# A change to a kernel

A Trainium2 kernel in raw Bass. Each change is traced through the code before it is run; then its result is given, and at the end why.

## The inputs

From the reference program:

~~~python
D_MODEL = 1024
BATCH = 1
SEQ = 512
DEPTH = 2
HEAD_DIM = 64
GRID_W = 64
NA_HEADS = 4
NA_WIN_ROWS = 8
NA_WIN_COLS = 16
DIL_HEADS = 6
DIL_PATTERNS = ((128, 1), (512, 4), (2048, 16))
DIL_Q_BLOCK = 128
CONV_CH = 384
CONV_WIDTH = 31
ROPE_THETA = 10000.0
NORM_EPS = 1e-6
NEG_INF = -1e30
NA_W = NA_HEADS * HEAD_DIM
DIL_W = DIL_HEADS * HEAD_DIM
D_MIX = NA_W + DIL_W + CONV_CH
D_IN = 4 * NA_W + 4 * DIL_W + 3 * CONV_CH
kernel_name = "hybrid_na_dilated_conformer_block"
_drawn_inputs = setup_inputs
def setup_inputs(seed: int = 0) -> dict:
    key = jax.random.key(seed)
    ks = jax.random.split(key, 13)
    f32 = jnp.float32
    x = jax.random.normal(ks[0], (BATCH, SEQ, D_MODEL), f32)
    norm_g = 1.0 + 0.01 * jax.random.normal(ks[1], (DEPTH, D_MODEL), f32)
    w_in = jax.random.normal(ks[2], (DEPTH, D_MODEL, D_IN), f32) * D_MODEL ** -0.5
    na_rpb = 0.02 * jax.random.normal(ks[3], (DEPTH, NA_HEADS, 2 * NA_WIN_ROWS - 1, 2 * NA_WIN_COLS - 1), f32)
    conv_w = jax.random.normal(ks[4], (DEPTH, CONV_WIDTH, CONV_CH), f32) * CONV_WIDTH ** -0.5
    conv_b = 0.01 * jax.random.normal(ks[5], (DEPTH, CONV_CH), f32)
    conv_ln_g = 1.0 + 0.01 * jax.random.normal(ks[6], (DEPTH, CONV_CH), f32)
    conv_ln_b = 0.01 * jax.random.normal(ks[7], (DEPTH, CONV_CH), f32)
    pw_w = jax.random.normal(ks[8], (DEPTH, CONV_CH, CONV_CH), f32) * CONV_CH ** -0.5
    pw_b = 0.01 * jax.random.normal(ks[9], (DEPTH, CONV_CH), f32)
    w_out = jax.random.normal(ks[10], (DEPTH, D_MIX, D_MODEL), f32) * D_MIX ** -0.5
    final_g = 1.0 + 0.01 * jax.random.normal(ks[11], (D_MODEL,), f32)
    return {"x": x, "norm_g": norm_g, "w_in": w_in, "na_rpb": na_rpb, "conv_w": conv_w,
            "conv_b": conv_b, "conv_ln_g": conv_ln_g, "conv_ln_b": conv_ln_b, "pw_w": pw_w,
            "pw_b": pw_b, "w_out": w_out, "final_g": final_g}
def setup_inputs(seed=0):
    import zlib
    import numpy as np
    out = dict(_drawn_inputs(seed))
    spreads = {}
    factors = {'norm_g': 8.0,
     'na_rpb': 8.0,
     'conv_b': 8.0,
     'conv_ln_g': 8.0,
     'conv_ln_b': 8.0,
     'pw_b': 8.0,
     'final_g': 5.652}
    for name, (base, spread) in spreads.items():
        noise = np.random.default_rng([zlib.crc32(name.encode()), seed]).standard_normal(out[name].shape)
        drawn = base * np.exp(spread * noise) if base else spread * noise
        out[name] = __import__('jax').numpy.asarray(drawn.astype(out[name].dtype))
    for name, factor in factors.items():
        out[name] = (out[name] * factor).astype(out[name].dtype)
    return out
~~~

## The kernel

This version passes the check below. Parts that the changes do not touch are left out, as marked.

~~~python
from contextlib import ExitStack
import numpy as np
import concourse.bass as bass
from concourse import mybir
F32 = mybir.dt.float32
F32R = mybir.dt.float32r
ALU = mybir.AluOpType
ACT = mybir.ActivationFunctionType
P = 128
SEQ = 512
D = 1024
DEPTH = 2
GRID_W = 64
ROWS = SEQ // GRID_W
HD = 64
NA_HEADS, DIL_HEADS = 4, 6
# ... lines 17 to 23 left out
KD = D // P
CT = CONV_CH // P
QT = SEQ // P
IN_TILES = [("cb", 0), ("bq", 0), ("ca", 0), ("bk", 0), ("cb", 1), ("ca", 1), ("bq", 1), ("cb", 2), ("bk", 1),
# ... lines 28 to 32 left out
PART_AT = {"aq": 0, "ak": 256, "av": 512, "ag": 768, "bq": 1024, "bk": 1408, "bv": 1792, "bg": 2176,
           "ca": 2560, "cb": 2944, "cg": 3328}
N_IN = len(IN_TILES)
PRE = 9
N_CH = N_IN + CT + KD
SPL = 5
# ... lines 39 to 42 left out
assert N_CH % SPL == 0
def by_engines(c):
    return c < PRE
PAIRS = 5
DPAIRS = DIL_HEADS // 2
UPP = 8
UNITS = PAIRS * UPP
LAG = 2
PROBS = LAG + 2
# ... lines 52 to 58 stand in the diff
BLK = 32
NA_STEP = P // 2
NA_BLOCKS = (SEQ - P) // NA_STEP + 1
NEG_TILE = 896
PREP = 8 + CT * TAPS + 4 * CT
P_G, P_W, P_B = 0, 8, 8 + CT * TAPS
P_LG, P_LB, P_PB = P_B + CT, P_B + 2 * CT, P_B + 3 * CT
TOGETHER = 2
PARTS = [(0, 0, 2), (1, 0, 2), (0, 2, 5), (1, 2, 5), (0, 5, KD), (1, 5, KD), (2, 0, KD // 2), (2, KD // 2, KD)]
FIRST = 3
# ... lines 69 to 75 stand in the diff
COL_HALF, BC_HALF = (5, 2), (6, 3)
X_LATE = 6
Y_BEFORE_W = 6
LN_SUM, LN_MEAN, LN_COL, LN_BC, LN_SILU = 24, 25, 28, 30, 31
def taps_in(c=None, n=None):
    if c is not None:
        if c < IN_TILES.index(("ca", 0)):
            return 0
# ... lines 84 to 87 left out
def unit(n):
    return n // UPP, n % 2, (n % UPP) // 2
def build(nc, xT, w_in, w_pw, w_out, prm, gfin, nabias, lncnt, rope, out):
    with ExitStack() as ctx:
# ... lines 92 to 95 left out
        def sem(name):
            return ctx.enter_context(nc.semaphore(name))
        x = sb("x", [P, KD, SEQ])
        act_hi = sb("act_hi", [P, KD, SEQ], F32R)
        act_lo = sb("act_lo", [P, KD, SEQ], F32R)
        y = sb("y", [P, KD, SEQ])
        w_hi = sb("w_hi", [P, SPL, KD, P], F32R)
        w_lo = sb("w_lo", [P, SPL, KD, P], F32R)
        q_hi = sb("q_hi", [P, 2, SEQ], F32R)
        q_lo = sb("q_lo", [P, 2, SEQ], F32R)
        k_hi = sb("k_hi", [P, 2, SEQ], F32R)
        k_lo = sb("k_lo", [P, 2, SEQ], F32R)
        v = sb("v", [P, 2, 4, NA_BLOCKS * BLK])
# ... lines 109 to 114 stand in the diff
        u = ub[:, 0:CT * (SEQ + 2 * HALO)].rearrange("p (j t) -> p j t", j=CT)
        acc2 = ub[:, CT * (SEQ + 2 * HALO):]
        s_hi = sb("s_hi", [P, CT, SEQ], F32R)
        s_lo = sb("s_lo", [P, CT, SEQ], F32R)
        th = sb("th", [P, SEQ])
        prob = sb("prob", [P, PROBS, SEQ])
        pT = sb("pT", [P, 2, QT, SEQ])
        raw = pT[:, :, :, :].rearrange("p r a (b t) -> p (r a b) t", t=P).rearrange("p (r k) t -> p r k t", r=RAW)
        bias = sb("bias", [P, 2, NKEY])
# ... lines 124 to 145 left out
        tp = bank("tp")
# ... lines 147 to 166 left out
        xhi_ready = sem("xhi_ready")
        xlo_ready = sem("xlo_ready")
        yhi_ready = sem("yhi_ready")
        ylo_ready = sem("ylo_ready")
        tile_done = sem("tile_done")
        act_used = sem("act_used")
# ... lines 173 to 180 left out
        conv_step = sem("conv_step")
        t2_ready = sem("t2_ready")
        zc_ready = sem("zc_ready")
        qk_hi = sem("qk_hi")
        qlo_ready = sem("qlo_ready")
        klo_ready = sem("klo_ready")
        s_ready = sem("s_ready")
        m_ready = sem("m_ready")
# ... lines 189 to 194 stand in the diff
        pair_final = sem("pair_final")
        th_ready = sem("th_ready")
        th_used = sem("th_used")
        hn_ready = sem("hn_ready")
        shi_ready = sem("shi_ready")
        slo_ready = sem("slo_ready")
        dve_own = sem("dve_own")
        v_blocks = sem("v_blocks")
# ... lines 203 to 220 left out
        ROPES = 2 * DPAIRS
# ... lines 222 to 225 left out
        ACC0 = N_CH + 2
        def chunk_src(l, c):
            if c < N_IN:
                return w_in[l, c], KD
            if c < N_IN + CT:
                return w_pw[l, c - N_IN], CT
            return w_out[l, c - N_IN - CT], KD
        def landed(l, c):
            return 16 * sum(not by_engines(d % N_CH) for d in range(c % SPL, N_CH * l + c + 1, SPL))
        def nth(l, c):
            return sum(by_engines(d % N_CH) == by_engines(c) for d in range(N_CH * l + c + 1))
# ... lines 237 to 243 left out
        def rows_of(c):
            return CT if N_IN <= c < N_IN + CT else KD
        def follows(l, c):
            l, c = (l, c) if c < N_CH else (l + 1, c - N_CH)
            return (l, c) if l < DEPTH else None
# ... lines 249 to 255 left out
        def emptied(l, c):
            return ACC0 + N_CH * l + c + 1
        def x_tile(l, k):
            return emptied(l - 1, N_IN + CT + k)
        def bank_of(c):
            return sc[c % 2] if c in (2, 3) else acc[c % 2]
        def v_tile(g):
            return IN_TILES.index(("bv", g) if g < DPAIRS else ("av", g - DPAIRS))
        def rope_of(c):
            kind, j = IN_TILES[c]
            return 2 * j + (kind == "bk") if kind in ("bq", "bk") else None
        def qk_of(c):
            kind, j = IN_TILES[c]
            return (j + (kind[0] == "a") * DPAIRS, kind[1] == "k") if kind[1] in "qk" else None
        def hi_at(c):
            if IN_TILES[c][0][0] == "a":
                return 2 * (c - PRE) + 2
            return 2 * (c - PRE) + (6 if c < PRE else 4)
        HI_AT = {hi_at(c): qk_of(c) for c, t in enumerate(IN_TILES) if t[0][1] in "qk"}
        def sum_at(c):
            return c + (2 if c < PRE else 1)
        SUM_AT = {sum_at(c): c for c, t in enumerate(IN_TILES) if t[0] in ("bq", "bk")}
        def tile_at(n):
# ... lines 279 to 284 stand in the diff
        QUADS = P // BLK
# ... lines 286 to 291 stand in the diff
        def v_buf(g):
            return zs if g == 1 else vB[:, :]
        def v_blocked(g):
            if g < DPAIRS:
                return v_buf(g).rearrange("p (j m t) -> p m j t", j=QUADS, t=BLK)
            return v_buf(g).rearrange("p (z m t) -> p m z t", z=2, t=BLK)
        def v_uses(l, g):
            return (2 if g % 2 else 3) * l + g // 2 + 1
        def na_block(b, half):
# ... lines 301 to 306 stand in the diff
        def row_x(a, half):
            return x_turned(half).rearrange("p i (k a t) -> p k a i t", a=QT, t=BLK)[:, :, a, :, :]
        def by_tile(t):
            return t.rearrange("p (k i t) -> p k i t", i=QUADS, t=BLK)
        res = pT[:, :, :, :].rearrange("p h k t -> p (h k) t")
        block = ctx.enter_context(nc.Block())
        @block.sync
        def _(sp):
            def load(l, c):
                m = nth(l, c) - 1
                if l and c < RAW:
                    sp.wait_ge(tile_done, N_CH * (l - 1) + N_IN + CT + c + 1)
                elif RAW <= m < RAW + FIRST:
                    sp.wait_ge(part_lo, part_with(m - RAW, KD - 1))
                elif m >= RAW + FIRST:
                    sp.wait_ge(lo_ready, m - RAW + 1 - FIRST)
                sp.dma_start(raw[:, m % RAW, :, :], w_in[l, c]).then_inc(raw_in[m % RAW], 16)
# ... lines 324 to 327 left out
            def load_part(i):
                c, part = part_of(i)
                sp.dma_start(raw[:, c, part, :], w_in[0, c][:, part, :]).then_inc(part_in[i], 16)
            def swap(l, r):
                sp.wait_ge(acc_free, emptied(l, IN_TILES.index(("bk" if r % 2 else "bq", r // 2))))
                for h in range(4):
                    o = 32 * (h ^ 1)
                    sp.dma_start(zsw[32 * h:32 * h + 32, :], zs[o:o + 32, :]).then_inc(swap_in, 16)
            def store_v(l, g):
                sp.wait_ge(v_blocks, PAIRS * l + g + 1)
                sp.dma_start(v_way[l, g], v_buf(g)).then_inc(v_stored, 16)
            def load_v(l, g):
                sp.wait_ge(v_stored, 16 * (PAIRS * l + g + 1))
                if PAIRS * l + g >= 2:
                    sp.wait_ge(pv_done, PAIRS * l + max(g - 1, 0))
                for j in range(QUADS):
                    to = v[BLK * j:BLK * (j + 1), g % 2]
                    if g < DPAIRS:
                        to, t = to[:, :, 0:BLK * QT], quadrant(v_way[l, g], j)
                    else:
                        first = BLK * (j // 2)
# ... lines 349 to 354 stand in the diff
            def load_x(half):
                sp.wait_ge(x_stored, 16 * (half + 1))
                for j in range(QUADS):
                    sp.dma_start(x_turned(half)[BLK * j:BLK * (j + 1)], quadrant(x_way[half], j)).then_inc(x_moved, 16)
            def load_bias(l, un):
                b = un - DUNITS
                sp.wait_ge(m_ready, UNITS * l + (un - 1 if b >= 2 else DUNITS - 4))
                sp.dma_start(bias[:, b % 2, :], nabias[l, b]).then_inc(bias_in[b % 2], 16)
            for i, (first, end) in enumerate(X_GROUPS):
# ... lines 364 to 366 left out
                sp.dma_start(x[:, first:end, :], xT[:, first:end, :]).then_inc(x_in[i], 16)
            for pt in PARTS_AT[KD]:
                load_part(pt)
            sp.dma_start(cs[:, :, :], rope).then_inc(const_in, 16)
            load(0, 3)
            sp.dma_start(cnt[:, :], lncnt).then_inc(const_in, 16)
            for c in range(RAW, RAW_AHEAD):
                load(0, c)
            for l in range(DEPTH):
# ... lines 376 to 379 left out
                if l == LAST:
                    sp.dma_start(gf[:, :], gfin).then_inc(gf_in, 16)
                for n in range(UNITS):
                    c, ends = tile_at(n)
                    if ends and (r := rope_of(c)) is not None:
                        swap(l, r)
                    if n == DUNITS - 4:
                        load_bias(l, DUNITS)
# ... lines 388 to 393 stand in the diff
                        load_v(l, V_LOADS[n])
                    if l == LAST and n in X_STORES:
# ... lines 396 to 401 stand in the diff
                if l + 1 < DEPTH:
                    sp.wait_ge(ylo_ready, KD * (l + 1))
                    sp.dma_start(par[:, :], prm[l + 1]).then_inc(par_in, 16)
                for c in range(N_IN, N_CH):
                    load_next(l, c)
            for a in range(QT):
                sp.wait_ge(res_act, a + 1)
                sp.wait_ge(res_dve, a + 1)
                sp.dma_start(out[a, :, :], res[:, 2 * a:2 * a + 2, :]).then_inc(out_in, 16)
            sp.wait_ge(out_in, 16 * QT)
        @block.tensor
        def _(pe):
            def products(c, a_hi, a_lo, first=0, end=None, order=None, ready=None, used=None):
                slot, to, K = c % SPL, bank_of(c), rows_of(c)
                end = K if end is None else end
                for i in range(first, end):
                    k = i if order is None else order[i]
                    if ready is not None:
                        pe.wait_ge(ready[0], ready[1] + i + 1)
                    nc.tensor.matmul(to[:, :], w_hi[:, slot, k, :], a_hi[:, k, :], start=i == 0, stop=False)
                    nc.tensor.matmul(to[:, :], w_lo[:, slot, k, :], a_hi[:, k, :], start=False, stop=False)
                    last = nc.tensor.matmul(to[:, :], w_hi[:, slot, k, :], a_lo[:, k, :], start=False, stop=i == K - 1)
                    if i == K - 1:
                        last.then_inc(tile_done, 1)
                    elif used is not None:
                        last.then_inc(used, 1)
            def open_tile(l, c):
                if l == 0 and c < FIRST:
                    pe.wait_ge(part_lo, part_with(c, 0))
                elif by_engines(c):
                    pe.wait_ge(lo_ready, nth_split(l, c))
                else:
                    pe.wait_ge(wlo_in[(N_CH * l + c) % SPL], landed(l, c))
                if c in (2, 3):
                    if l:
                        pe.wait_ge(m_ready, UNITS * l)
                else:
                    pe.wait_ge(acc_free, emptied(l, c - (4 if c in (4, 5) else 2)))
            def in_tile(l, c, first=0, end=KD, ready=None):
                if first == 0:
                    open_tile(l, c)
                elif l == 0 and c < FIRST:
                    pe.wait_ge(part_lo, part_with(c, first))
                products(c, act_hi, act_lo, first, end, order=X_ORDER[l], ready=ready)
            def first_products(i):
                for c in range(TOGETHER):
                    to, part = bank_of(c), part_with(c, i)
                    pe.wait_ge(part_hi, part)
                    pe.wait_ge(xhi_ready, i + 1)
                    nc.tensor.matmul(to[:, :], w_hi[:, c, i, :], act_hi[:, i, :], start=i == 0, stop=False)
                    pe.wait_ge(part_lo, part)
                    nc.tensor.matmul(to[:, :], w_lo[:, c, i, :], act_hi[:, i, :], start=False, stop=False)
                    pe.wait_ge(xlo_ready, i + 1)
                    last = nc.tensor.matmul(to[:, :], w_hi[:, c, i, :], act_lo[:, i, :], start=False, stop=i == KD - 1)
                    if i == KD - 1:
                        last.then_inc(tile_done, 1)
            def row_products(half, kps):
# ... lines 459 to 465 stand in the diff
                for i, a in ([(i, a) for a in range(QT) for i in ks] if ks[-1] == KD - 1 else
                             [(i, a) for i in ks for a in range(QT)]):
                    if half == 0:
                        pe.wait_ge(ylo_ready, KD * LAST + i + 1)
                    c, w = OUT0 + KD // 2 * half + i // 2, slice(QT * (i % 2), QT * (i % 2 + 1))
                    slot = c % SPL
                    if a == 0 and i % 2 == 0:
                        pe.wait_ge(wlo_in[slot], landed(LAST, c))
                    to, rows, k = ROW_BANKS[half][a], slice(a * P, (a + 1) * P), K_ORDER[i]
                    nc.tensor.matmul(to[:, :], act_hi[:, k, rows], w_hi[:, slot, w, :], start=i == 0, stop=False)
                    nc.tensor.matmul(to[:, :], act_hi[:, k, rows], w_lo[:, slot, w, :], start=False, stop=False)
                    last = nc.tensor.matmul(to[:, :], act_lo[:, k, rows], w_hi[:, slot, w, :], start=False,
# ... lines 478 to 482 left out
            def take_misc(l, k):
                pe.wait_ge(misc_free, MISC_L * l + k)
                if PAIRS * l + PAIRS_BEFORE[k]:
                    pe.wait_ge(pair_final, PAIRS * l + PAIRS_BEFORE[k])
# ... lines 487 to 500 left out
            def scores(l, n):
                g, _, b = unit(n)
                if n % UPP == 0:
                    pe.wait_ge(qlo_ready, PAIRS * l + g + 1)
                    pe.wait_ge(klo_ready, PAIRS * l + g + 1)
                if n:
                    pe.wait_ge(m_ready, UNITS * l + n)
                for b in range(b, b + 2):
                    first, w = (0, SEQ) if g < DPAIRS else (ROWS * NA_LO[b], NKEY)
                    for i, (q, k) in enumerate(((q_hi, k_hi), (q_lo, k_hi), (q_hi, k_lo))):
                        for h in range(2):
                            own = slice(HD * h, HD * (h + 1))
                            last = nc.tensor.matmul(sc[2 * (b % 2) + h][:, 0:w], q[own, g % 2, b * P:(b + 1) * P],
                                                    k[own, g % 2, first:first + w], start=i == 0, stop=i == 2)
                            if i == 2:
                                last.then_inc(s_ready, 1)
# ... lines 517 to 533 stand in the diff
                    pe.wait_ge(pair_final, PAIRS * l + g)
                if g < DPAIRS:
                    for k in range(QT):
                        for i in range(QUADS):
                            last = nc.tensor.matmul(ob[BLK * i:BLK * (i + 1), :], v_of(g, i, k),
                                                    pT[:, BLK * i // HD, k, :], start=k == 0, stop=k == QT - 1)
                else:
                    for b in range(QT):
                        for half in range(2):
# ... lines 543 to 549 stand in the diff
                take_misc(l, MISC_MEAN)
                pe.wait_ge(add_done, ADD_L * l + LN_ADDS)
                nc.tensor.matmul(misc[:, :], mean_w[:, :], ssq[:, :], start=True, stop=True).then_inc(misc_ready, 1)
            pe.wait_ge(consts, 5)
            for _ in range(WARM):
                nc.tensor.matmul(misc[:, 0:P], ones[:, :], ident[:, :], start=True, stop=True)
            for l in range(DEPTH):
                if l == 0:
                    pe.wait_ge(acc_free, emptied(0, -2))
                    for i in range(KD):
                        first_products(i)
                else:
                    in_tile(l, 0, ready=(xlo_ready, KD * l))
# ... lines 563 to 567 left out
                        norm_bc(l, MISC_BC, 2 * l + 1)
                scores(l, 0)
                for n in range(SLOTS):
                    if n < UNITS:
                        in_tile(l, tile_at(n)[0], n % 2 * KD // 2, (n % 2 + 1) * KD // 2)
                        if n + 1 < UNITS and (n + 1) % 4 == 0:
                            scores(l, n + 1)
                    else:
                        c = N_IN + n - UNITS
# ... lines 577 to 585 stand in the diff
                    if n == LN_COL:
# ... lines 587 to 601 stand in the diff
        def _(act):
            def negate(l, c):
                K = rows_of(c)
                act.wait_ge(whi_in[c % SPL], landed(l, c))
                nc.scalar.activation(w_lo[:, c % SPL, 0:K, :], w_hi[:, c % SPL, 0:K, :].bitcast(F32), ACT.Copy,
                                     scale=-1.0).then_inc(neg_ready, 1)
            def split_hi(l, c):
                m = nth(l, c) - 1
                if N_CH * l + c >= SPL:
                    act.wait_ge(tile_done, N_CH * l + c - SPL + 1)
# ... lines 612 to 622 left out
            def first_squares(i):
                nc.scalar.activation(y[:, i, :], x[:, X_ORDER[0][i], :], ACT.Square).then_inc(sq_ready, 1)
# ... lines 625 to 635 left out
            def x_hi(l, i):
                k = X_ORDER[l][i]
                x_there(l, k)
                if l:
                    if i < KD - 1:
                        act.wait_ge(act_used, (KD - 1) * (l - 1) + i + 1)
                    else:
                        act.wait_ge(tile_done, N_CH * l)
                nc.scalar.activation(act_hi[:, k, :], x[:, k, :], ACT.Copy,
# ... lines 645 to 649 left out
            def exps(l, n):
                w = SEQ if n < DUNITS else NKEY
                act.wait_ge(m_ready, UNITS * l + n + 1)
                nc.scalar.activation(prob[:, n % PROBS, 0:w], prob[:, n % PROBS, 0:w], ACT.Exp, scale=-1.0,
                                     bias=nmx[:, n % 4:n % 4 + 1],
                                     accum_out=den[:, n % 4:n % 4 + 1]).then_inc(e_ready, 1)
            def norm(l, n):
                w = SEQ if n < DUNITS else NKEY
                act.wait_ge(r_ready, UNITS * l + n + 1)
                nc.scalar.activation(prob[:, n % PROBS, 0:w], prob[:, n % PROBS, 0:w], ACT.Copy,
                                     scale=rden[:, n % 4:n % 4 + 1]).then_inc(p_ready, 1)
            def qk_split(l, g, is_k):
                if g < DPAIRS:
                    act.wait_ge(zc_ready, ROPES * l + 2 * g + is_k + 1)
                else:
                    act.wait_ge(acc_free, emptied(l, IN_TILES.index(("ak" if is_k else "aq", g - DPAIRS))))
# ... lines 666 to 677 stand in the diff
                if i == 0:
                    act.wait_ge(tile_done, N_CH * l + N_IN)
                if k >= KD - CT:
                    act.wait_ge(acc_free, emptied(l, N_IN + k - (KD - CT)))
                else:
                    act.wait_ge(pair_final, PAIRS * l + Y_OF_PAIR.index(k) + 1)
                nc.scalar.activation(act_hi[:, k, :], y[:, k, :], ACT.Copy).then_inc(yhi_ready, 1)
            def row_squares(a, half):
# ... lines 686 to 693 left out
            def load_first(to, src, done):
                act.dma_start(to, src).then_inc(done, 16)
# ... lines 696 to 704 left out
            for l in range(DEPTH):
# ... lines 706 to 719 left out
                    squares(l, KD - 1, KD - 1)
                for c in range(PRE):
                    split_next(l, c)
                    kind, j = IN_TILES[c]
                    if kind == "cb":
                        mid = u[:, j, HALO:HALO + SEQ]
                        act.wait_ge(acc_free, emptied(l, c))
                        nc.scalar.activation(mid, mid, ACT.Tanh).then_inc(cbt_ready, 1)
# ... lines 728 to 734 stand in the diff
                    if 0 < n <= UNITS:
                        norm(l, n - 1)
                    if n < UNITS:
                        if n % 2 == 0:
                            split_next(l, tile_at(n)[0])
                    elif n < SLOTS - 1:
                        split_next(l, N_IN + n - UNITS)
                    if n and n in HI_AT:
# ... lines 743 to 755 left out
                    if n and n % 2 == 0 and n <= UNITS:
                        c = tile_at(n - 1)[0]
                        kind, j = IN_TILES[c]
                        if kind in Y_OF_GATE:
                            act.wait_ge(acc_free, emptied(l, c))
                            tanh(l, (kind, j), y[:, Y_OF_GATE[kind] + j, :])
                    if n >= UNITS:
                        y_hi(l, n - UNITS)
                for i in range(SLOTS - UNITS, KD):
                    y_hi(l, i)
                    if i == Y_BEFORE_W - 1:
                        split_next(l, N_IN + CT - 1)
                for c in range(N_IN + CT, N_CH):
                    split_next(l, c)
                    if c > N_IN + CT and l < LAST:
                        k = c - (N_IN + CT) - 1
# ... lines 772 to 780 left out
        def _(pool):
            def load_hi(l, c):
                src, K = chunk_src(l, c)
                if N_CH * l + c >= SPL:
                    pool.wait_ge(tile_done, N_CH * l + c - SPL + 1)
# ... lines 786 to 818 left out
            for l in range(DEPTH):
# ... lines 820 to 847 left out
                for c in range(N_IN, N_CH):
                    hi_next(l, c)
                    lo_next(l, c)
                    if c >= N_IN + CT + 2 and l < LAST:
                        add_squares(l + 1, c - (N_IN + CT) - 1)
# ... lines 853 to 857 left out
        def _(dve):
# ... lines 859 to 880 left out
            def empty_tile(l, c):
                kind, j = IN_TILES[c]
                dve.wait_ge(tile_done, N_CH * l + c + 1)
                if kind == "cb":
                    scaled(u[:, j, HALO:HALO + SEQ], c, 0.5).then_inc(acc_free, 1)
                elif kind == "ca":
# ... lines 887 to 893 left out
                elif kind in ("bq", "bk"):
                    scaled(zs, c, HD ** -0.5 if kind == "bq" else 1.0).then_inc(acc_free, 1)
                    dve.wait_ge(acc_free, emptied(l, c))
                    is_k = kind == "bk"
                    if PAIRS * l + j:
                        dve.wait_ge(klo_ready if is_k else qlo_ready, PAIRS * l + j)
                    nc.vector.tensor_tensor(zc[:, int(is_k), :], zs, cs[:, 0, :], ALU.mult).then_inc(dve_own, 1)
                    own[0] += 1
                elif kind in ("bv", "av"):
                    g = j if kind == "bv" else DPAIRS + j
                    if PAIRS * l + g:
                        dve.wait_ge(v_blocks, PAIRS * l + g)
                    (scaled if kind == "bv" else scaled_by_column)(vT[:, :], c, 1.0).then_inc(acc_free, 1)
                    dve.wait_ge(acc_free, emptied(l, c))
                    before = {0: (l - 1, PAIRS - 1), 2: (l, 0), 3: (l, 2), 4: (l, 3)}.get(g)
                    if before is not None and before[0] >= 0:
                        dve.wait_ge(v_stored, 16 * (PAIRS * before[0] + before[1] + 1))
                    nc.vector.transpose(v_blocked(g), vT[:, :].rearrange("p (m j t) -> p m j t", m=v_blocked(g).shape[1],
                                                                         t=BLK)).then_inc(v_blocks, 1)
                elif kind == "aq":
                    def by_block(a):
                        return a.rearrange("p (r b c) -> p r b c", b=QT, r=ROWS)
                    dve.wait_ge(qlo_ready, PAIRS * l + DPAIRS + j)
# ... lines 917 to 919 left out
                elif kind == "ak":
                    dve.wait_ge(klo_ready, PAIRS * l + DPAIRS + j)
                    scaled_by_column(zc[:, 1, :], c, HD ** -0.5).then_inc(acc_free, 1)
                else:
                    scaled(y[:, Y_OF_GATE[kind] + j, :], c, 0.5).then_inc(acc_free, 1)
# ... lines 925 to 929 left out
            def split_lo(l, g, is_k):
                dve.wait_ge(qk_hi, 2 * (PAIRS * l + g) + is_k + 1)
# ... lines 932 to 934 left out
            def turn_blocks(half):
                if half == 0:
                    dve.wait_ge(conv_step, STEPS * DEPTH)
                else:
                    dve.wait_ge(x_stored, 16)
                to = ub[:, 0:KD // 2 * SEQ].rearrange("p (j k a t) -> p k a j t", j=QUADS, k=KD // 2, t=BLK)
                for k in range(*X_TILES[half]):
                    nc.vector.transpose(to[:, k - X_TILES[half][0]], x[:, k, :].rearrange("p (a j t) -> p a j t", a=QT, t=BLK))\
                        .then_inc(x_blocks, 1)
            def conv_taps(l, first, count):
                for i in range(first, min(first + count, STEPS)):
# ... lines 946 to 955 left out
                    elif t == 1:
                        ins = nc.vector.tensor_scalar(dst, src, w, None, ALU.mult)
                    elif t < TAPS:
                        ins = nc.vector.scalar_tensor_tensor(out=dst, in0=src, scalar=w, in1=dst, op0=ALU.mult,
                                                             op1=ALU.add)
                    else:
                        a = y[:, KD - CT + j, :]
                        ins = nc.vector.tensor_tensor(a, a, acc2[:, :], ALU.add)
                    ins.then_inc(conv_step, 1)
# ... lines 965 to 972 stand in the diff
                    w, i = NKEY, n - DUNITS
                    dve.wait_ge(bias_in[i % 2], 16 * (UPP * l + i // 2 + 1))
                    add = bias[:, i % 2, :]
# ... lines 976 to 981 stand in the diff
            def silu(l, key, t):
                dve.wait_ge(th_ready, TH_L * l + TH_SEQ.index(key) + 1)
                nc.vector.scalar_tensor_tensor(out=t, in0=th[:, :], scalar=1.0, in1=t, op0=ALU.add,
                                               op1=ALU.mult).then_inc(th_used, 1)
            def gated(l, g):
                dve.wait_ge(pv_done, PAIRS * l + g + 1)
                gate = ("bg", g) if g < DPAIRS else ("ag", g - DPAIRS)
                dve.wait_ge(th_used, TH_L * l + TH_SEQ.index(gate) + 1)
                t = y[:, Y_OF_PAIR[g], :]
                if g < DPAIRS:
                    ins = nc.vector.tensor_tensor(t, ob[:, :], t, ALU.mult)
                else:
                    t = t.rearrange("p (r b c) -> p r b c", b=QT, r=ROWS)
                    o = ob[:, :].rearrange("p (b r c) -> p r b c", b=QT, r=ROWS)
                    ins = nc.vector.tensor_tensor(t, o, t, ALU.mult)
                ins.then_inc(pair_final, 1)
            def pointwise(l, j):
                dve.wait_ge(tile_done, N_CH * l + N_IN + j + 1)
                dve.wait_ge(th_used, TH_L * l + TH_SEQ.index(("cg", j)) + 1)
                t = y[:, KD - CT + j, :]
                nc.vector.scalar_tensor_tensor(out=t, in0=acc[(N_IN + j) % 2][:, :],
                                               scalar=par[:, P_PB + j:P_PB + j + 1], in1=t, op0=ALU.add,
                                               op1=ALU.mult).then_inc(acc_free, 1)
            def y_lo(l, i):
                k = K_ORDER[i]
                dve.wait_ge(yhi_ready, KD * l + i + 1)
                nc.vector.tensor_tensor(act_lo[:, k, :], y[:, k, :], act_hi[:, k, :], ALU.subtract)\
                    .then_inc(ylo_ready, 1)
            def add_product(l, k):
                c = N_IN + CT + k
                dve.wait_ge(tile_done, N_CH * l + c + 1)
# ... lines 1013 to 1033 left out
            def first_sums(to, i, sums):
# ... lines 1035 to 1037 left out
                nc.vector.tensor_tensor(ssq[:, :] if i == KD // 2 and to == 0 else y[:, to, :], y[:, to, :], y[:, i, :],
                                        ALU.add).then_inc(add_done, 1)
            def x_lo(l, i):
                k = X_ORDER[l][i]
                dve.wait_ge(xhi_ready, KD * l + i + 1)
                nc.vector.scalar_tensor_tensor(out=act_lo[:, k, :], in0=x[:, k, :],
                                               scalar=par[:, P_G + k:P_G + k + 1], in1=act_hi[:, k, :],
# ... lines 1045 to 1048 left out
            for l in range(DEPTH):
# ... lines 1050 to 1058 left out
                if l == 0:
                    for pt in PARTS_AT[KD]:
                        part_split(pt)
                    for to, i, sums in SUMS:
                        first_sums(to, i, sums)
# ... lines 1064 to 1076 left out
                    if c in SUM_AT:
                        rotated(l, rope_of(SUM_AT[c]))
                    empty_tile(l, c)
                    conv_taps(l, taps, taps_in(c=c))
                    taps += taps_in(c=c)
                    weights_next(l, c)
                for n in range(SLOTS):
                    if n < UNITS and n % 2 == 0:
                        maxima(l, n)
# ... lines 1086 to 1093 stand in the diff
                        nc.vector.tensor_tensor(s_lo[:, j - 1, :], y[:, KD - CT + j - 1, :], s_hi[:, j - 1, :],
                                                ALU.subtract).then_inc(slo_ready, 1)
                    if phase == 1 and 0 <= j < CT:
                        silu(l, ("ln", j), y[:, KD - CT + j, :])
                    if n and n % 2 == 1:
                        c = tile_at(n - 2)[0] if 2 <= n <= UNITS + 1 else 0
                        if n >= 2 and IN_TILES[c][0] in Y_OF_GATE:
                            kind, j = IN_TILES[c]
                            silu(l, (kind, j), y[:, Y_OF_GATE[kind] + j, :])
# ... lines 1103 to 1136 left out
                for i in range(CT - 1, KD):
                    if K_ORDER[i] == Y_OF_PAIR[PAIRS - 1]:
                        gated(l, PAIRS - 1)
# ... lines 1140 to 1143 left out
                for k in range(KD - 1):
                    weights_next(l, N_IN + CT + k)
                    add_product(l, k)
                weights_next(l, N_CH - 1)
# ... lines 1148 to 1159 left out
            dve.wait_ge(x_moved, MOVED * len(X_TILES))
            dve.wait_ge(tile_done, N_CH * LAST + OUT0 + KD // 2)
# ... lines 1162 to 1181 left out
def by_rows(a):
    a = a.reshape(KD, P, 2, D // 2)[K_ORDER]
# ... lines 1184 to 1190 left out
def rope_table():
    half = HD // 2
    ang = np.arange(SEQ)[None, :] * 10000.0 ** (-np.arange(half) * 2.0 / HD)[:, None]
# ... lines 1194 to 1196 left out
def na_bias(rpb):
# ... lines 1198 to 1209 left out
    full = full.reshape(L, NA_HEADS // 2, 2, QT, P, NKEY).transpose(0, 1, 3, 2, 4, 5)
    return np.ascontiguousarray(full.reshape(L, 2 * UPP, P, NKEY))
def kernel(x, norm_g, w_in, na_rpb, conv_w, conv_b, conv_ln_g, conv_ln_b, pw_w, pw_b, w_out, final_g):
# ... lines 1213 to 1216 left out
    def tiles(a):
        return a.reshape(DEPTH, -1, P).transpose(0, 2, 1)
    order = [PART_AT[kind] // P + j for kind, j in IN_TILES]
    taps = conv_w.transpose(0, 2, 1).reshape(DEPTH, CT, P, TAPS).transpose(0, 2, 1, 3).reshape(DEPTH, P, CT * TAPS)
    arrays = {
        "xT": x[0].T.reshape(KD, P, SEQ).transpose(1, 0, 2),
        "w_in": by_partition(w_in)[:, order],
# ... lines 1224 to 1233 left out
    aps = [nc.dram_tensor(k, a.shape, mybir.dt.from_np(a.dtype), kind="ExternalInput").ap() for k, a in arrays.items()]
    aps.append(nc.dram_tensor("out", (QT, P, D), F32, kind="ExternalOutput").ap())
# ... lines 1236 to 1238 left out
~~~

## The check

Each version is built for the chip and then run in the instruction-level simulator with its race detector on. The run must end, and the outputs must be finite and agree with the reference within bounds. A version can fail by a data race, a semaphore race, a deadlock, NaN or inf, wrong values, a read of memory that it has not written, or a refusal by the build. The simulator fills memory that was never written with NaN and refuses most reads of bytes that still belong to an earlier tile. The race detector takes semaphore waits and drains, with what follows from them, as order. Queue order serves between TensorE's matmuls and transposes, except in the row-tile case below; on another engine it does not order a compute instruction's write after an earlier compute instruction's read, whatever the distance. It also counts as data races, when nothing orders them, two engines on one PSUM bank and 32-partition quadrant, reads included; two matmuls from different row tiles of one tiling mode into one bank and quadrant; and two Pool instructions in which different Q7 cores both read or both write the same 16 partitions, the cores being counted from each operand's start partition. A wait on an engine's compute instruction covers its earlier compute instructions. Most reads of SBUF or PSUM bytes last written under another tensor's name are refused, padding included.

## Change 1, to the kernel above

~~~diff
--- before.py
+++ after.py
@@ -52,7 +52,7 @@
 SLOTS = UNITS + LAG + 1
 DUNITS = DPAIRS * UPP
 Y_OF_PAIR = [2, 3, 4, 0, 1]
-K_ORDER = [2, 3, 4, 0, 5, 6, 1, 7]
+K_ORDER = [2, 3, 4, 0, 5, 6, 7, 1]
 NAW = 32
 NA_LO = [0, 8, 24, 32]
 NKEY = ROWS * NAW
@@ -69,7 +69,7 @@
 ON_SCALAR = 1
 PARTS_AT = {0: [0], 1: [1], 2: [2, 3], 5: [4, 5], KD: [6, 7]}
 X_GROUPS = [(0, 1), (1, 2), (2, 3), (3, 5), (5, 6), (6, 8)]
-X_ORDER = [list(range(KD))] + [K_ORDER] * (DEPTH - 1)
+X_ORDER = [list(range(KD))] + [[2, 3, 4, 0, 5, 6, 1, 7]] * (DEPTH - 1)
 WARM = 10
 EARLY = RAW_AHEAD
 SUMS = [(0, 1, 0), (2, 3, 0), (4, 5, 0), (0, 2, 2), (6, 7, 0), (4, 6, 5), (0, 4, 6)]
@@ -109,6 +109,7 @@
         vT = sb("vT", [P, SEQ])
         vB = sb("vB", [P, SEQ])
         v_way = nc.dram_tensor("v_way", (DEPTH, PAIRS, P, SEQ), F32, kind="Internal").ap()
+        p_way = nc.dram_tensor("p_way", (DEPTH, UNITS - DUNITS, P, NKEY), F32, kind="Internal").ap()
         x_way = nc.dram_tensor("x_way", (2, P, KD // 2 * SEQ), F32, kind="Internal").ap()
         zc = sb("zc", [P, 2, SEQ])
         ub = sb("ub", [P, CT * (SEQ + 2 * HALO) + SEQ])
@@ -189,6 +190,9 @@
         e_ready = sem("e_ready")
         r_ready = sem("r_ready")
         p_ready = sem("p_ready")
+        p_blocks = sem("p_blocks")
+        p_stored = sem("p_stored")
+        p_moved = [sem(f"p_moved{i}") for i in range(PAIRS - DPAIRS)]
         t_ready = sem("t_ready")
         pt_ready = sem("pt_ready")
         pv_done = sem("pv_done")
@@ -279,6 +283,7 @@
             return PRE + n // 2, n % 2 == 1
         ROW_BANKS = [tuple(sc), (acc[0], acc[1], tp, misc)]
         ROW_PARTS = [(0, [0]), (0, [1]), (0, [2]), (0, [3]), (1, [0]), (1, [1]), (1, [2, 3])]
+        LAST_PAIR = ROW_PARTS[3]
         LAST = DEPTH - 1
         OUT0 = N_IN + CT
         ROOTS = 2 * DEPTH
@@ -286,6 +291,9 @@
         MOVED = 16 * QUADS
         V_STORES = {4: 0, 12: 1, 16: 2, 23: 3, 31: 4}
         V_LOADS = {5: 0, 13: 1, 17: 2, 24: 3, 32: 4}
+        P_STORES = {DUNITS + LAG + 1 + 2 * s: s for s in range((UNITS - DUNITS) // 2 - 1)}
+        P_LOADS = {30: 0, 34: 1, 38: 2}
+        PV_LOCAL = 38
         X_TILES = [(0, KD // 2), (KD // 2, KD)]
         X_BLOCKS = {33: 0}
         X_STORES, X_LOADS = {37: 0}, {39: 0}
@@ -301,6 +309,9 @@
             return ROWS * NA_LO[b] // NA_STEP + 2 * half
         def quadrant(t, j):
             return t.rearrange("(i p) (j c) -> j p i c", p=BLK, j=QUADS)[j]
+        def local(u):
+            flat = pT[:, :, :, :].rearrange("p r a t -> p (r a t)")
+            return flat[:, NKEY * u:NKEY * (u + 1)].rearrange("p (i h t) -> p i h t", i=QUADS, t=BLK)
         def x_turned(half):
             first, end = X_TILES[half]
             return x[:, first:end, :].rearrange("p k t -> p (k t)").rearrange("p (i b) -> p i b", i=QUADS)
@@ -349,6 +360,19 @@
                         t = v_way[l, g].rearrange("(i p) (z c) -> z p i c", p=BLK, z=2)[j % 2]
                         t = t[:, :, first:first + BLK * NA_BLOCKS]
                     sp.dma_start(to, t).then_inc(v_moved[g % 2], 16)
+            def store_p(l, s):
+                sp.wait_ge(p_blocks, (UNITS - DUNITS) * l + 2 * s + 2)
+                at = 2 * s % PROBS
+                sp.dma_start(p_way[l, 2 * s:2 * s + 2].rearrange("u p c -> p u c"),
+                             prob[:, at:at + 2, NKEY:]).then_inc(p_stored, 16)
+            def load_p(l, q):
+                sp.wait_ge(p_stored, 16 * ((UNITS - DUNITS) // 2 * l + 2 * q + 2))
+                sp.wait_ge(pv_done, PAIRS * l + DPAIRS)
+                flat = pT[:, :, :, :].rearrange("p r a t -> p (r a t)")
+                t = p_way[l, 4 * q:4 * q + 4].rearrange("u (i p) (j c) -> j p (u i) c", p=BLK, j=QUADS)
+                for j in range(QUADS):
+                    to = flat[BLK * j:BLK * (j + 1), 4 * NKEY * q:4 * NKEY * (q + 1)]
+                    sp.dma_start(to.rearrange("p (b c) -> p b c", b=4 * QUADS), t[j]).then_inc(p_moved[q // 2], 16)
             def store_x(half):
                 sp.wait_ge(x_blocks, KD // 2 * (half + 1))
                 sp.dma_start(x_way[half], ub[:, 0:KD // 2 * SEQ]).then_inc(x_stored, 16)
@@ -388,6 +412,10 @@
                         load_bias(l, DUNITS + 1)
                     if DUNITS <= n < UNITS - 2:
                         load_bias(l, n + 2)
+                    if n in P_STORES:
+                        store_p(l, P_STORES[n])
+                    if n in P_LOADS:
+                        load_p(l, P_LOADS[n])
                     if n in V_STORES:
                         store_v(l, V_STORES[n])
                     if n in V_LOADS:
@@ -396,6 +424,8 @@
                         store_x(X_STORES[n])
                     if l == LAST and n in X_LOADS:
                         load_x(X_LOADS[n])
+                store_p(l, (UNITS - DUNITS) // 2 - 1)
+                load_p(l, (UNITS - DUNITS) // 4 - 1)
                 if l == LAST:
                     store_x(1)
                     load_x(1)
@@ -459,7 +489,7 @@
                 if kps[0] == 0 and half == 0:
                     pe.wait_ge(m_ready, UNITS * DEPTH)
                 elif kps[0] == 0:
-                    pe.wait_ge(pt_ready, UNITS * DEPTH)
+                    pe.wait_ge(pt_ready, DUNITS * DEPTH)
                     pe.wait_ge(pair_final, PAIRS * DEPTH)
                     pe.wait_ge(acc_free, emptied(LAST, N_IN + 2))
                 ks = [2 * kp + kk for kp in kps for kk in range(2)]
@@ -517,17 +547,19 @@
             def turn(l, n):
                 g, h, b = unit(n)
                 pe.wait_ge(p_ready, UNITS * l + n + 1)
-                if UNITS * l + n:
-                    pe.wait_ge(pt_ready, UNITS * l + n)
-                blocks = QT if g < DPAIRS else NKEY // P
-                for k in range(blocks):
+                if DUNITS * l + n:
+                    pe.wait_ge(pt_ready, DUNITS * l + n)
+                for k in range(QT):
                     last = nc.tensor.transpose(tp[:, k * P:(k + 1) * P],
                                                prob[:, n % PROBS, k * P:(k + 1) * P], ident[:, :])
                 last.then_inc(t_ready, 1)
             def v_of(g, i, block):
                 return v[:, g % 2, i, BLK * block:BLK * (block + 1)]
             def values(l, g):
-                pe.wait_ge(pt_ready, UNITS * l + UPP * (g + 1))
+                if g < DPAIRS:
+                    pe.wait_ge(pt_ready, DUNITS * l + UPP * (g + 1))
+                else:
+                    pe.wait_ge(p_moved[g - DPAIRS], 2 * MOVED * (l + 1))
                 pe.wait_ge(v_moved[g % 2], MOVED * v_uses(l, g))
                 pe.wait_ge(misc_free, MISC_L * l + USES_BEFORE[g])
                 if g >= 1:
@@ -543,7 +575,7 @@
                             for i in range(QUADS):
                                 last = nc.tensor.matmul(ob[BLK * i:BLK * (i + 1), b * P:(b + 1) * P],
                                                         v_of(g, i, na_block(b, half)),
-                                                        pT[:, BLK * i // HD, half, b * P:(b + 1) * P],
+                                                        local(UPP * (g - DPAIRS) + 2 * b + BLK * i // HD)[:, :, half],
                                                         start=half == 0, stop=half == 1)
                 last.then_inc(pv_done, 1)
             def ln_mean(l):
@@ -577,9 +609,11 @@
                         open_tile(l, c)
                         pe.wait_ge(slo_ready, CT * (l + 1))
                         products(c, s_hi, s_lo)
-                    if n >= UPP + LAG and n % UPP == LAG and n < UNITS + LAG:
+                    if n >= UPP + LAG and n % UPP == LAG and n <= DUNITS + LAG:
                         values(l, n // UPP - 1)
-                    if LAG <= n < UNITS + LAG:
+                    if n == PV_LOCAL:
+                        values(l, DPAIRS)
+                    if LAG <= n < DUNITS + LAG:
                         turn(l, n - LAG)
                     if n == LN_MEAN:
                         ln_mean(l)
@@ -587,15 +621,20 @@
                         norm_col(l, MISC_LCOL, ADD_L * (l + 1))
                     if n == LN_BC:
                         norm_bc(l, MISC_LBC, 2 * l + 2)
-                values(l, PAIRS - 1)
                 if l == LAST:
                     for half, kps in ROW_PARTS:
+                        if (half, kps) == LAST_PAIR:
+                            values(l, PAIRS - 1)
                         row_products(half, kps)
                     break
-                c = N_IN + CT
-                open_tile(l, c)
-                products(c, act_hi, act_lo, order=K_ORDER, ready=(ylo_ready, KD * l))
-                for c in range(N_IN + CT + 1, N_CH):
+                for c in range(N_IN + CT, N_IN + CT + 2):
+                    open_tile(l, c)
+                    products(c, act_hi, act_lo, 0, KD - 1, order=K_ORDER, ready=(ylo_ready, KD * l))
+                    if c == N_IN + CT:
+                        values(l, PAIRS - 1)
+                for c in range(N_IN + CT, N_IN + CT + 2):
+                    products(c, act_hi, act_lo, KD - 1, KD, order=K_ORDER, ready=(ylo_ready, KD * l))
+                for c in range(N_IN + CT + 2, N_CH):
                     open_tile(l, c)
                     products(c, act_hi, act_lo, order=K_ORDER, used=act_used if c == N_CH - 1 else None)
         @block.scalar
@@ -666,12 +705,10 @@
                 nc.scalar.activation((k_hi if is_k else q_hi)[:, g % 2, :], zc[:, int(is_k), :], ACT.Copy).then_inc(qk_hi, 1)
             def empty_turn(l, n):
                 g, h, b = unit(n)
-                act.wait_ge(t_ready, UNITS * l + n + 1)
+                act.wait_ge(t_ready, DUNITS * l + n + 1)
                 if n % UPP == 0 and g:
                     act.wait_ge(pv_done, PAIRS * l + g)
-                kk = QT if g < DPAIRS else NKEY // P
-                nc.scalar.activation(pT[:, h, 0:kk, b * P:(b + 1) * P],
-                                     tp[:, 0:kk * P].rearrange("p (k t) -> p k t", t=P),
+                nc.scalar.activation(pT[:, h, :, b * P:(b + 1) * P], tp[:, :].rearrange("p (k t) -> p k t", t=P),
                                      ACT.Copy).then_inc(pt_ready, 1)
             def y_hi(l, i):
                 k = K_ORDER[i]
@@ -728,7 +765,7 @@
                     if (gk := HI_AT.get(2 * (c - PRE) + 2)) is not None:
                         qk_split(l, *gk)
                 for n in range(SLOTS):
-                    if n > LAG:
+                    if LAG < n <= DUNITS + LAG:
                         empty_turn(l, n - LAG - 1)
                     if n < UNITS:
                         exps(l, n)
@@ -965,8 +1002,10 @@
             def maxima(l, n):
                 g, h, b = unit(n)
                 dve.wait_ge(s_ready, UNITS * l + n + 1)
-                if n >= PROBS:
-                    dve.wait_ge(t_ready, UNITS * l + n - PROBS + 1)
+                if PROBS <= n < DUNITS + PROBS:
+                    dve.wait_ge(t_ready, DUNITS * l + n - PROBS + 1)
+                elif n >= PROBS:
+                    dve.wait_ge(p_blocks, (UNITS - DUNITS) * l + n - PROBS - DUNITS + 1)
                 if g < DPAIRS:
                     w, add = SEQ, cnt[:, P * (QT - 1 - b):P * (QT - 1 - b) + SEQ]
                 else:
@@ -976,6 +1015,14 @@
                 nc.vector.tensor_tensor_reduce(out=prob[:, n % PROBS, 0:w], in0=sc[n % 4][:, 0:w], in1=add, scale=-1.0,
                                                scalar=3e38, op0=ALU.add, op1=ALU.min,
                                                accum_out=nmx[:, n % 4:n % 4 + 1]).then_inc(m_ready, 1)
+            def turn_p(l, n):
+                dve.wait_ge(p_ready, UNITS * l + n + 1)
+                u = n - DUNITS
+                if u >= PROBS:
+                    dve.wait_ge(p_stored, 16 * ((UNITS - DUNITS) // 2 * l + (u - PROBS) // 2 + 1))
+                t = prob[:, n % PROBS, :]
+                nc.vector.transpose(t[:, NKEY:].rearrange("p (j h t) -> p h j t", j=QUADS, t=BLK),
+                                    t[:, 0:NKEY].rearrange("p (h j t) -> p h j t", j=QUADS, t=BLK)).then_inc(p_blocks, 1)
             def reciprocal(l, n):
                 dve.wait_ge(e_ready, UNITS * l + n + 1)
                 nc.vector.reciprocal(rden[:, n % 4:n % 4 + 1], den[:, n % 4:n % 4 + 1]).then_inc(r_ready, 1)
@@ -1086,8 +1133,12 @@
                         maxima(l, n + 1)
                     if 0 < n <= UNITS:
                         reciprocal(l, n - 1)
-                    if n > UPP + LAG and n % UPP == LAG + 1 and n < SLOTS - 1:
+                    if DUNITS + LAG <= n < UNITS + LAG:
+                        turn_p(l, n - LAG)
+                    if n > UPP + LAG and n % UPP == LAG + 1 and n <= DUNITS + LAG + 1:
                         gated(l, n // UPP - 1)
+                    if n == PV_LOCAL + 1:
+                        gated(l, DPAIRS)
                     j, phase = divmod(n - LN_SILU, 2)
                     if phase == 1 and 0 < j <= CT:
                         dve.wait_ge(shi_ready, CT * l + j)
~~~

### Trace

1. The hunks, in order.
 - `K_ORDER` ends 6, 7, 1. `X_ORDER[1]` keeps the old 2,3,4,0,5,6,1,7.
 - New DRAM `p_way`; new semaphores `p_blocks`, `p_stored`, `p_moved[0..1]`.
 - New `LAST_PAIR`, `P_STORES`, `P_LOADS`, `PV_LOCAL`, and the view `local(u)` on `pT`.
 - SP gains `store_p` and `load_p`, in the slots and after them.
 - `pt_ready` and `t_ready` now count 24 units a layer. `values` waits on `p_moved` for pairs 3 and 4, and its matmuls read `local`.
 - PE moves `values(l, 3)` to slot 38 and `values(l, 4)` into the output products. Two tiles are open together in layer 0.
 - ACT's `empty_turn` serves dilated units only.
 - DVE's `maxima` waits on `p_blocks`; `turn_p` is new; `gated(l, 3)` moves to slot 39.

2. Constants: UNITS 40, DUNITS 24, UPP 8, LAG 2, PROBS 4, NKEY 8*32 = 256, SLOTS 43, QUADS 4, MOVED 64. `P_STORES` is {27:0, 29:1, 31:2, 33:3, 35:4, 37:5, 39:6}; store 7 comes after the slots. Loads stand at slots 30, 34, 38 and after the slots.

3. Is the layout of the local path right? `turn_p` reads columns (h j t) and writes (j h t) into columns 256..511. The DVE transpose works in 32×32 blocks, so partition quadrant i keeps its query block i. `load_p` moves column group j (64 wide) to partitions 32j..32j+31 and places it at block 4u+i. `local(u)[:, :, half]` then yields 4*32 = 128 queries for key half*128+32j+p. The size is 16*256 = 4096 = 2*4*512 elements of `pT`. The last unit, 39, is u = 15 and ends at 4096. The layout holds.

4. Does `load_p` overwrite `pT` while pair 2 is read? It waits `pv_done >= 5l+3`, and `values(l, 2)` is the third increment, at PE slot 26. The `pT` writes by ACT also precede that through `pt_ready`. In the other direction, `values(0, 4)` waits `p_moved[1] >= 128`, which is loads 2 and 3 at 64 each, the full count.

5. `raw` aliases `pT`, so when does layer 1's first raw load come? It waits `tile_done` of tile N_IN+CT. That tile's last product is issued after `values(0, 4)` on PE, so the reads of `pT` are earlier. The row path at the last layer puts `values(l, 4)` before `ROW_PARTS[3]`, while `ROW_PARTS[0..2]` need i 0..5 only. i = 7 is y tile 1, which is pair 4. No cycle appears there.

6. Two open tiles: N_IN+CT and N_IN+CT+1 use `acc[0]` and `acc[1]` in some order. The second waits for the pointwise emptying of tile N_IN+2, which precedes `gated(l, 4)` in DVE's program. Each tile's `start` falls at i = 0 and its stop at i = 7, in separate banks. Closed.

7. `prob` slots: units 24..27 write the lower half after `t_ready >= 24l+n-3`, so PE's transposes of units 20..23 are done, which also covers `turn_p`'s upper-half write. From unit 28, `maxima` waits `p_blocks >= 16l+n-27`; n = 28 asks 1, unit 24's transpose. In layer 1, n = 0..3 overwrite both halves. `s_ready` there follows `values(0, 4)` on PE, then `p_moved`, then the `p_stored` wait of `load_p(0, 3)` at 128. Closed.

8. `turn_p` for u >= 4 overwrites an upper half that a store reads. Its wait is `p_stored >= 16 * (8l + (u-4)//2 + 1)`. For l = 0, u = 4 this is 16, meant for store 0. Which increments can be in flight then? SP issues `store_p(0)` at slot 27 after `p_blocks >= 2`, and `store_p(1)` at slot 29 after `p_blocks >= 4`. Both increment the one semaphore `p_stored` by 16. SP waits for `p_stored` only in `load_p(0)` at slot 30.

9. Does anything hold store 1 until store 0 lands? Slots 28 and 29 have `load_bias` waits on `m_ready` 29 and 30. Maxima of unit 29 asks only `p_blocks >= 2`. The fourth `p_blocks` increment is u = 3, for which `turn_p` has no `p_stored` wait. DVE's bias waits for units 30 and 31 cover loads issued before `store_p(1)`, and unit 32's is issued before `load_p(0)`. So DVE can stand at `p_stored >= 16` while store 1 runs.

10. Does one queue order them? The Trainium skill (DMA: Bandwidth & Descriptors) says that completion is not FIFO per issuing engine, and that two DMAs in flight on one semaphore let a wait pass on the later one's increments. The value 16 might thus be made up by store 1 while store 0 still reads slot 0's upper half; whether unit 30's bias wait, on a load issued after store 0, excludes this is not traced here. The same question recurs at u = 5, 8, 9, 12 and 13. For u = 6, the value 32 closes, because `load_p(0)` is waited before store 2 is issued. By contrast `v_stored` is followed in each case by a `load_v` that waits for it before the next store.

11. The order split: tile N_CH-1 runs in `K_ORDER` with `used=act_used`, incremented at i = 0..6, so the seventh belongs to k = 7. `x_hi(1, 6)` now takes k = 1 and waits `act_used >= 7`. PE's i = 7 still reads `act_hi[:, 1]`. Before the change the two orders matched. `x_there(1, 1)`'s body is left out; `x_tile(1, 1)` names only output tile 1. The surrounding ACT calls are partly left out too, but the printed guard no longer covers this write, so a data race at the layer boundary is likely.

12. The two suspected faults ranked: the shared `p_stored` wait is met first, in layer 0 at local unit 4. The `act_hi` overwrite comes later, at the start of layer 1, and partly depends on unprinted lines. The forecast is a semaphore race at `turn_p`, with a data race as the nearest alternative.

Verdict before the run: it fails with a semaphore race (chance of passing: 6 in 100).

### Result

The version failed with a data race.

~~~text
RaceCondition: Single-core race (core 0)
WRITE(act_hi) without proper synchronization with prior op READ(act_hi) which is PE instruction #1269, but this WRITE is only synchronized with PE instructions through #1267.
Prior Instruction I-1936 :  PE Matmult out=[dt.float32@acc1_set:[[512, 128], [1, 512]]] in=[dt.float32r@act_hi_set+512:[[4096, 128], [1, 512]], dt.float32r@w_lo_set+4224:[[5120, 128], [1, 128]]] start_tensor_calc=False stop_tensor_calc=False tile_size=(128, 128) tile_position=(0, 0) 
Current Instruction I-3891 : ACT Activation wait:S[act_used]>=7 out=[dt.float32r@act_hi_set+512:[[4096, 128], [1, 512]]] in=[dt.float32@x_set+512:[[4096, 128], [1, 512]], 0, dt.float32@par_set+1:[[113, 128], [1, 1]], 0] func=ActivationFunctionType.Copy  update:S[xhi_ready]++1
~~~

## Trying a fix

Step 11 found it: `act_hi_set+512` is k = 1, I-3891 waits `act_used` >= 7, which reaches only PE #1267, while #1269 reads that tile. The last tile must follow `X_ORDER[l + 1]`. Steps 8 to 10's suspected `p_stored` ambiguity gets a wait too.

~~~diff
--- before.py
+++ after.py
@@ -363,4 +363,6 @@
             def store_p(l, s):
                 sp.wait_ge(p_blocks, (UNITS - DUNITS) * l + 2 * s + 2)
+                if s % 2:
+                    sp.wait_ge(p_stored, 16 * ((UNITS - DUNITS) // 2 * l + s))
                 at = 2 * s % PROBS
                 sp.dma_start(p_way[l, 2 * s:2 * s + 2].rearrange("u p c -> p u c"),
@@ -637,5 +639,5 @@
                 for c in range(N_IN + CT + 2, N_CH):
                     open_tile(l, c)
-                    products(c, act_hi, act_lo, order=K_ORDER, used=act_used if c == N_CH - 1 else None)
+                    products(c, act_hi, act_lo, order=X_ORDER[l + 1], used=act_used if c == N_CH - 1 else None)
         @block.scalar
         def _(act):
~~~

The seventh `act_used` increment now belongs to k = 1, and `tile_done` still covers k = 7. All operands are ready before these tiles, so their order is free. Odd stores now wait for the preceding store; even ones already follow a `load_p` wait or start a layer. Neither wait closes a cycle, since the awaited store is already issued. The main remaining risk is a fault hidden in layer 1 or in the final row products. Chance of passing: 85 in 100.

The patched version passed the check.

The run confirms the patched version as a whole, which was not run on a chip. The patch adds one wait, met by each odd store, so "Neither wait" should read "The added wait does not close a cycle"; the other hunk changes only an order. Reordering the output tiles cures the `act_hi` fault and gives up nothing of the change; the last tile alone needed it. The added `p_stored` wait holds each odd store until the one before it has landed, at the price of overlap between the two. The check's need of it is not proven.

## Why change 1 failed

The deciding rule is in the code: a counting wait protects a tile from being overwritten only if the awaited increments cover the last read of that tile. Before the change `K_ORDER` and `X_ORDER[1]` both ended 6, 1, 7, so the seventh increment covered k = 1.

A chip would be exposed too. The Trainium skill's architecture page says that engines run in parallel, ordered only by semaphores, and that unsynced access to the same memory is a real hazard.

The trace in hindsight. Step 11 found the reported pair, with the right count. Step 12 is right that the write comes later than the `p_stored` wait, but it went wrong in discounting the write because it "partly depends on unprinted lines" and in ranking `p_stored` above it. The printed `x_hi` guard and both order lists already gave a mismatch, and `x_tile(1, 1)` points to an output tile before N_CH-1.

Step 12 also assumed, from the counts of steps 8 to 10, that the checker would report a semaphore race at `turn_p` first. The failing run reported none before the later `act_hi` write. The patched version adds a wait in `store_p` that settles what `turn_p` counts, so it does not show whether the checker would have objected afterwards.

Steps 9 and 10 are right that in the failing version no printed wait holds store 1 until store 0 has landed, but step 10 left untraced what it means that before `turn_p` of unit 28 DVE waits for unit 30's bias load, which was issued after store 0 on the same queue and the same 16 engines. One queue does not order the two stores across DMA engines; the patched version's wait in `store_p` does.

To carry over. When a change permutes the order in which tiles are consumed, compare it index by index with every list that another engine uses to turn a semaphore count into a tile to overwrite. The lists may differ where each awaited count still covers the last use of its tile.
